# A change to a kernel

A Trainium2 kernel in Tile. Each change is traced through the code before it is run; then its result is given, and at the end why.

## The inputs

From the reference program:

~~~python
D_MODEL = 1024
BATCH = 1
SEQ = 512
DEPTH = 2
DEC_BATCH = 1
DEC_SEQ = 512
PAST_LEN = 128
HEAD_DIM = 64
ATTN_PATTERNS = ((128, 1), (512, 4), (2048, 16))
N_PATTERNS = len(ATTN_PATTERNS)
ATTN_HEADS_PER_GROUP = 4
N_ATTN_HEADS = N_PATTERNS * ATTN_HEADS_PER_GROUP
ATTN_WIDTH = N_ATTN_HEADS * HEAD_DIM
ATTN_OUT = ATTN_HEADS_PER_GROUP * HEAD_DIM
ALIBI_MAX_EXP = 8.0
HYENA_WIDTH = D_MODEL // 4
HYENA_BANDS = 16
HYENA_EMB = 2 * HYENA_BANDS + 1
HYENA_FFN = 64
HYENA_TARGET = 1e-2
HYENA_FAST_DECAY = 0.3
HYENA_SLOW_DECAY = 1.5
IN_PROJ_WIDTH = 3 * ATTN_WIDTH + 3 * HYENA_WIDTH
MIX_OUT_WIDTH = ATTN_OUT + HYENA_WIDTH
RWKV_HEAD = 64
RWKV_HEADS = D_MODEL // RWKV_HEAD
DECAY_LORA = max(32, int(round(1.8 * D_MODEL ** 0.5 / 32)) * 32)
AAA_LORA = max(32, int(round(1.8 * D_MODEL ** 0.5 / 32)) * 32)
GATE_LORA = max(32, int(round(0.6 * D_MODEL ** 0.8 / 32)) * 32)
D_FF = ((8 * D_MODEL) // 3 + 127) // 128 * 128
RMS_EPS = 1e-6
GN_EPS = 64e-5
~~~

The reference program's inputs, by name, type and shape:

~~~text
x_prompt: float32 [1, 512, 1024]
x_sample: float32 [1, 512, 1024]
c_prompt: float32 [1, 1024]
c_sample: float32 [1, 1024]
l0_ada_w: float32 [1024, 6144]
l0_ada_b: float32 [6144]
l0_norm1: float32 [1024]
l0_norm2: float32 [1024]
l0_w_in: float32 [1024, 3072]
l0_short_w: float32 [3, 768]
l0_short_b: float32 [768]
l0_filt_w1: float32 [33, 64]
l0_filt_b1: float32 [64]
l0_filt_w2: float32 [64, 64]
l0_filt_b2: float32 [64]
l0_filt_w3: float32 [64, 64]
l0_filt_b3: float32 [64]
l0_filt_w4: float32 [64, 512]
l0_filt_freq: float32 [64]
l0_filt_bias: float32 [256]
l0_w_out: float32 [512, 1024]
l0_ffn_up: float32 [1024, 5632]
l0_ffn_conv_w: float32 [3, 2816]
l0_ffn_conv_b: float32 [2816]
l0_ffn_down: float32 [2816, 1024]
l1_ada_w: float32 [1024, 6144]
l1_ada_b: float32 [6144]
l1_norm1: float32 [1024]
l1_norm2: float32 [1024]
l1_mu: float32 [6, 1024]
l1_w_r: float32 [1024, 1024]
l1_w_k: float32 [1024, 1024]
l1_w_v: float32 [1024, 1024]
l1_w_o: float32 [1024, 1024]
l1_w0: float32 [2, 1024]
l1_w1: float32 [2, 1024, 64]
l1_w2: float32 [2, 64, 1024]
l1_a0: float32 [2, 1024]
l1_a1: float32 [2, 1024, 64]
l1_a2: float32 [2, 64, 1024]
l1_g1: float32 [1024, 160]
l1_g2: float32 [160, 1024]
l1_k_k: float32 [1024]
l1_k_a: float32 [1024]
l1_r_k: float32 [16, 64]
l1_ln_w: float32 [1024]
l1_ln_b: float32 [1024]
l1_ffn_up: float32 [1024, 5632]
l1_ffn_conv_w: float32 [3, 2816]
l1_ffn_conv_b: float32 [2816]
l1_ffn_down: float32 [2816, 1024]
final_norm: float32 [1024]
~~~

## The kernel

This version passes the check below. Parts that the changes do not touch are left out, as marked.

~~~python
import itertools
import math
from contextlib import ExitStack
import concourse.bass as bass
import concourse.tile as tile
from concourse import mybir
F32 = mybir.dt.float32
F32R = mybir.dt.float32r
AF = mybir.ActivationFunctionType
ALU = mybir.AluOpType
AX = mybir.AxisListType
PSUM = bass.MemoryType.PSUM
DRAM = bass.MemoryType.DRAM
D = 1024
L = 512
NS = 2
T = NS * L
KC = D // 128
DFF = 2816
NF = DFF // 128
NIN = 24
LORA = 64
GL = 160
C = 32
GRAIN, BEHIND = 1, True
SPLIT, LAG = 4, 4
PW = [25, 40, 463, 20, 380, 20, 1800, 95, 50, 25, 10, 240, 21, 10, 435]
NCH = L // C
NPAIR = NCH // 2
VEC = {}
def _vec_layout():
    at = 0
    for name, n in (("adab0", 48), ("adab1", 48), ("n1_0", 8), ("n2_0", 8), ("n1_1", 8), ("n2_1", 8), ("fin", 8),
                    ("sw", 18), ("sb", 6), ("fbias", 2), ("cw0", 66), ("cb0", 22), ("cw1", 66), ("cb1", 22),
                    ("mu", 48), ("w0", 16), ("a0", 16), ("kk", 8), ("ka", 8), ("rk", 8), ("lnw", 8), ("lnb", 8),
                    ("fb1", 1), ("fb2", 1), ("fb3", 1), ("freq", 1), ("fw", 8), ("rest", 1)):
        VEC[name] = at
        at += n
    return at
NV = _vec_layout()
class K:
    def __init__(self, tc, a, outs):
        self.tc, self.nc, self.a, self.o = tc, tc.nc, a, outs
        self.ctx = ExitStack()
        self.side = ["left", "right"]
        self.grain, self.behind, self.last = KC, False, None
    def pool(self, name, bufs=1, space=None, ctx=None, side=None):
        kw = {} if space is None else {"space": space}
        if side:
            kw["side"] = side
        return (ctx or self.ctx).enter_context(self.tc.tile_pool(name=name, bufs=bufs, **kw))
    def ps(self, name="ps"):
        pool = self.psm[self.cur] or self.psl or self.psd
        return pool.tile([128, 512], F32, tag="pd" if pool is self.psd else "ps", name=name)
    def v(self, name, i=0, n=1):
        return self.vecs[:, VEC[name] + i:VEC[name] + i + n]
    def after(self, ins, prev):
        self.tc.add_manual_dep(ins.ins, prev.ins.name, mybir.DependencyInfo(mybir.DependencyClass.NoSync,
                               mybir.DependencyReason.DATA), reason="psum group order")
    def mm(self, *a, **k):
        return self.nc.tensor.matmul(*a, **k)
    def tr(self, *a, **k):
        return self.nc.tensor.transpose(*a, **k)
    @staticmethod
    def weave(*gens):
        live = [[0.0, g] for g in gens]
        while live:
            e = min(live, key=lambda e: e[0])
            r = next(e[1], None)
            if r is None:
                live.remove(e)
            else:
                e[0] += r + 1e-3
                yield r
    def load_w(self, src, nk, m=128, rows=128):
# ... lines 76 to 78 left out
        raw = self.wp.tile([128, 1024], F32, tag="wraw", bufs=2, name="wraw")[:rows, :n]
        nc.scalar.dma_start(raw, src)
        hi, lo = [], []
        for o in range(0, n, 512):
            w = min(512, n - o)
            h = pool.tile([128, 512], F32R, tag="whi", bufs=3, name="whi")[:rows, :w]
            nc.scalar.copy(h, raw[:, o:o + w])
            for p in range(0, w, 512):
                w2 = min(512, w - p)
                l = pool.tile([128, 512], F32R, tag="wlo", bufs=3, name="wlo")[:rows, :w2]
# ... lines 89 to 92 left out
    def mm3(self, out, w, x, first, last):
        nc = self.nc
        self.mm(out, w[0], x[0], start=first, stop=False)
        self.mm(out, w[0], x[1], start=False, stop=False)
        self.last = self.mm(out, w[1], x[0], start=False, stop=last)
    def dense(self, src, nk, xs, evac, m=128, before=()):
        wh, wl = self.load_w(src, nk, m)
        ps = self.psd.tile([128, 512], F32, tag="pd", name="pd")
        for k in range(nk):
            self.mm3(ps[:m], (wh[k], wl[k]), xs(k), k == 0, k == nk - 1)
            if (k + 1) % self.grain == 0 and k + 1 < nk:
                yield self.grain * 648
        yield from before
        evac(ps[:m])
        yield (nk % self.grain or self.grain) * 648
    def split(self, pool, src, shape, tag, bufs, hi_act=True, lo_eng=None):
        nc = self.nc
        hi = pool.tile(shape, F32R, tag=tag + "h", bufs=bufs, name=tag + "h")
        lo = pool.tile(shape, F32R, tag=tag + "l", bufs=bufs, name=tag + "l")
        if hi_act:
            nc.scalar.copy(hi, src)
        else:
            nc.vector.tensor_copy(hi, src)
        (lo_eng or nc.vector).tensor_tensor(lo, src, hi.bitcast(F32), ALU.subtract)
        return hi, lo
    def setup(self):
# ... lines 119 to 124 left out
        self.cT = cp.tile([128, KC, NS], F32, name="cT")
        nc.scalar.dma_start(self.cT, a["cT"])
        self.vecs = cp.tile([128, NV], F32, name="vecs")
        nc.scalar.dma_start(self.vecs, a["vecs"])
        self.ident = cp.tile([128, 128], F32, name="ident")
        nc.scalar.dma_start(self.ident, a["ident"])
        self.ones = cp.tile([128, 128], F32, name="ones")
        nc.vector.memset(self.ones, 1.0)
        self.mhalf = cp.tile([128, 8], F32, name="mhalf")
        nc.vector.memset(self.mhalf, -0.5)
        self.rc = [cp.tile([128, 4], F32, name=f"rc{s}") for s in range(NS)]
        self.c0 = ExitStack()
        self.sc = self.pool("sc", ctx=self.c0, side="right").tile([128, KC, 32], F32, name="sc")
# ... lines 138 to 142 left out
        for n, shape in (("feat", [33, 512]), ("filt_w1", [33, 64]), ("filt_w2", [64, 64]), ("filt_w3", [64, 64])):
            t = self.hf.tile(shape, F32, name=n)
            nc.scalar.dma_start(t, a[n])
            self.small.append(t)
        sg = cp.tile([128, KC, NS], F32, name="sg")
        nc.scalar.activation(sg, self.cT, AF.Sigmoid)
        nc.vector.tensor_tensor(self.sc[:, :, 0:NS], sg, self.cT, ALU.mult)
        self.ada = [cp.tile([128, 48, NS], F32, name=f"ada{l}") for l in range(2)]
        self.A, self.psm, self.psl, self.at, self.wq = {}, {}, None, {}, {}
        self.r = [cp.tile([128, L], F32, name=f"r{s}") for s in range(NS)]
        sd = lambda n, shape: self.dp.tile(shape, F32, name=n)
# ... lines 154 to 157 left out
    def xsrc(self, i, s):
        return self.a["xT"][:, :, s * L:s * L + L] if i == 0 else self.xd[i, s]
    def ada_params(self, l, order, side):
        nc = self.nc
        for g in order:
            with ExitStack() as ctx:
                ap = self.pool(f"ada{l}{g}", bufs=1, ctx=ctx, side=side)
                ps = self.ps()
                for j in range(4):
                    for h in range(4):
                        w = ap.tile([128, 2, 512], F32, tag="adaw", bufs=6 if (l, g) == (0, 0) else 3, name="adaw")
                        nc.sync.dma_start(w, self.a[f"adaw{l}"][g * 4 + j, :, h * 2:h * 2 + 2])
                        for k in range(2):
                            self.mm(ps[32 * j:32 * j + 32], self.sc[:, h * 2 + k], w[:, k], start=h + k == 0,
                                             stop=h * 2 + k == 7)
                        yield 2 * 230
                m = ap.tile([128, 512], F32, tag="adam", name="adam")
# ... lines 175 to 184 left out
    def mod_cols(self, l, which):
        nc = self.nc
        o = 24 * which
        if (l, which) not in self.A:
            A = self.cp.tile([128, KC, NS], F32, name=f"A{l}{which}")
            nv = self.v(f"n{which + 1}_{l}", 0, 8)
            for s in range(NS):
                nc.vector.scalar_tensor_tensor(A[:, :, s], self.ada[l][:, o + 8:o + 16, s], 1.0, nv, ALU.add, ALU.mult)
            self.A[l, which] = A
        return self.A[l, which], self.ada[l][:, o:o + 8]
    def load_x(self, pool, i, s):
        x = [pool.tile([128, L], F32, name=f"x{c}") for c in range(KC)]
        for c in range(KC):
            self.nc.sync.dma_start(x[c], self.xsrc(i, s)[:, c])
        return x
    def stat_add(self, s, c, x, sq):
        nc = self.nc
        if c == 0:
            nc.scalar.activation(self.r[s], x, AF.Square)
        else:
            t = sq()
            nc.scalar.activation(t, x, AF.Square)
            nc.vector.tensor_tensor(self.r[s], self.r[s], t, ALU.add)
    def stat_end(self, s):
        nc = self.nc
        yield 3000
        ps = self.psd.tile([128, 512], F32, tag="pd", name="pd")
# ... lines 212 to 219 left out
        ps = self.psd.tile([128, 512], F32, tag="pd", name="pd")
        self.mm(ps, self.ones, self.r[s], start=True, stop=True)
        nc.scalar.copy(self.r[s], ps)
        yield 4000
    def modnorm(self, l, which, s, x, tmp, pool=None, keep=None):
        nc = self.nc
        A, B = self.mod_cols(l, which)
        hs = {}
        for c in range(KC):
            t = tmp.tile([128, L], F32, tag="nt", bufs=2, name="nt")
            nc.vector.tensor_tensor(t, x[c], self.r[s], ALU.mult)
            h = t if keep is None else keep(c)
            nc.scalar.activation(h, t, AF.Identity, bias=B[:, c, s:s + 1], scale=A[:, c, s:s + 1])
            if keep is None:
                hs[c] = self.split(pool, t, [128, L], f"h{c}", 1, lo_eng=nc.gpsimd if c % 2 else None)
        return hs
    def residual(self, pool, src, dst, l, row, s, m, ps):
        nc = self.nc
        t = pool.tile([128, L], F32, tag="res", bufs=2, name="res")
        nc.sync.dma_start(t, src[:, m])
        nc.vector.scalar_tensor_tensor(t, ps, self.ada[l][:, row + m, s:s + 1], t, ALU.mult, ALU.add)
        nc.sync.dma_start(dst[:, m], t)
        self.stat_add(s, m, t, lambda: pool.tile([128, L], F32, tag="sq", name="sq"))
    def dwconv(self, t, ps, w, b):
        nc = self.nc
        nc.scalar.activation(t, ps, AF.Identity, bias=b, scale=w(1))
        nc.vector.scalar_tensor_tensor(t[:, 1:], ps[:, :L - 1], w(0), t[:, 1:], ALU.mult, ALU.add)
        nc.vector.scalar_tensor_tensor(t[:, :L - 1], ps[:, 1:], w(2), t[:, :L - 1], ALU.mult, ALU.add)
    def ffn(self, l, s, groups=(4, 4, 4, 4, 3, 3)):
        nc, a, side = self.nc, self.a, self.side[s]
        G0 = max(groups)
        with ExitStack() as ctx:
# ... lines 252 to 263 left out
            for G in groups:
                mids = []
                for j in range(j0, j0 + G):
                    act = tp.tile([128, L], F32, tag="fa", bufs=2, name="fa")
                    def evac_a(ps, j=j, act=act):
                        self.dwconv(act, ps, lambda i: self.v(f"cw{l}", i * NF + j), self.v(f"cb{l}", j))
                        nc.scalar.activation(act, act, AF.Gelu_apprx_tanh)
                    def evac_g(ps, j=j, act=act):
                        nc.vector.tensor_tensor(act, act, ps, ALU.mult)
                        mids.append(self.split(mp, act, [128, L], "mid", G0))
                    yield from self.dense(a[f"up{l}"][j], KC, xs, evac_a)
                    yield from self.dense(a[f"up{l}"][NF + j], KC, xs, evac_g)
                for m in range(KC):
                    def evac_d(ps, m=m):
                        nc.vector.scalar_tensor_tensor(x[m], ps, self.ada[l][:, 40 + m, s:s + 1], x[m], ALU.mult, ALU.add)
                        if j0 + G == NF:
                            if l == 0:
                                nc.sync.dma_start(self.xd[2, s][:, m], x[m])
                            self.stat_add(s, m, x[m], lambda: tp.tile([128, L], F32, tag="fa", bufs=2, name="sq"))
# ... lines 283 to 290 left out
    def perm(self, ap, g, b):
        if g == 0:
            return ap[:, b * 128:b * 128 + 128]
        return ap.rearrange("p (i r) -> p r i", r=4)[:, b]
    def unperm(self, ap, g):
        return ap if g == 0 else ap.rearrange("p (i r) -> p r i", r=4)
    def unperm_src(self, ap, g):
        return ap if g == 0 else ap.rearrange("p (r i) -> p r i", r=4)
    def hyena_filter(self):
        nc, a, tp = self.nc, self.a, self.hf
        dc = tp.tile([128, 4, 512], F32, name="dc")
        df = tp.tile([128, 4, 512], F32, name="df")
        w4 = tp.tile([64, 512], F32, name="w4")
        win = tp.tile([128, 4, 256], F32, name="win")
# ... lines 305 to 307 left out
        fb = tp.tile([64, 3], F32, name="fb")
# ... lines 309 to 316 left out
        MAGIC = 12582912.0
        for i, w in enumerate((w1, w2, w3)):
            ps = self.ps()
            self.mm(ps[:64], w, h, start=True, stop=True)
            z = tp.tile([64, 512], F32, tag="fz", name="fz")
            nc.scalar.activation(z, ps[:64], AF.Identity, bias=fb[:, i:i + 1], scale=fq)
            n = tp.tile([64, 512], F32, tag="fn", name="fn")
# ... lines 324 to 328 left out
            h = tp.tile([64, 512], F32, tag="fh", name="fh")
# ... lines 330 to 332 left out
        P = tp.tile([128, 4, 256], F32, name="P")
        Q = tp.tile([128, 4, 256], F32, name="Q")
        hw = tp.tile([128, 4, 2, 256], F32, name="hw")
# ... lines 336 to 345 left out
        one = tp.tile([128, 128], F32, name="one")
        nc.vector.memset(one, 1.0)
        ps = self.ps()
# ... lines 349 to 351 left out
        rn = tp.tile([128, 256], F32, name="rn")
# ... lines 353 to 356 left out
        alt = tp.tile([128, 4, 128], F32, name="alt")
# ... lines 358 to 360 left out
        F = tp.tile([128, 10, 256], F32, name="F")
        for part, (tab, src) in enumerate(((dc, P), (df, Q))):
# ... lines 363 to 380 left out
    def attention(self, s, hs, ap, op, then, early):
        nc, a = self.nc, self.a
        xs = lambda k: hs[k]
        nd = op.tile([128, 3, 4, 2, 4], F32, name="nd")
        z = op.tile([128, 516], F32, name="places")
        nc.sync.dma_start(z, a["places"])
        nm, den = nd[:, :, :, 0], nd[:, :, :, 1]
        rel = ap.tile([128, 640], F32, name="rel")
        nc.sync.dma_start(rel, a["rel"])
        O, V, qk = {}, {}, {}
        def project(g, hp):
            if hp == 0:
                V[g] = ap.tile([128, 4, 256], F32, tag="V", bufs=2, name="V")
                pv = [self.psd.tile([128, 512], F32, tag="pd", name="pv") for _ in range(2)]
# ... lines 395 to 409 left out
            for i, m in enumerate((g * 2 + hp, 6 + g * 2 + hp)):
                t = ap.tile([128, L], F32, tag=f"qk{i}", bufs=2, name=f"qk{i}")
# ... lines 412 to 421 left out
    def attend(self, ap, g, hp, qk, V, rel, nm, den, O, op):
# ... lines 423 to 425 left out
        for h in range(2):
# ... lines 427 to 431 left out
            if g == 0:
                for b in range(4):
# ... lines 434 to 437 left out
                    sb = ap.tile([128, 512], F32, tag="sb", bufs=3, name="sb")
# ... lines 439 to 444 left out
            else:
# ... lines 446 to 448 left out
                sb = ap.tile([128, 512], F32, tag="sb", bufs=3, name="sb")
# ... lines 450 to 456 left out
        t = op.tile([128, L], F32, tag=f"O{g}{hp}", name="O")
        nc.scalar.copy(self.unperm(t, g), self.unperm_src(ops, g))
        O[g, hp] = t
    def attend_blocks(self, ap, g, head, row, blocks, V, nm, den, ops, last):
        nc = self.nc
        for b, p, keys in blocks:
# ... lines 463 to 467 left out
            pt = ap.tile([128, 384], F32, tag="pt", bufs=2, name="pt")
# ... lines 469 to 479 left out
    def combine(self, s, ap, nd, z, O, out):
        nc = self.nc
        ps = self.ps()
# ... lines 483 to 489 left out
        t = [ap.tile([128, 4, 4], F32, name=f"cmb{i}") for i in range(2)]
        e, de = [ap.tile([128, 3, 4, 4], F32, name=f"cme{i}") for i in range(2)]
# ... lines 492 to 515 left out
    def hyena_in(self, s, hs, pool, tmp):
        nc = self.nc
        xs = lambda k: hs[k]
        x0 = [pool.tile([128, L], F32, name=f"hx{i}") for i in range(2)]
        z = [pool.tile([128, L], F32, name=f"hz{i}") for i in range(2)]
        for part, c in ((1, 0), (1, 1), (2, 0), (2, 1), (0, 0), (0, 1)):
            i = part * 2 + c
            def evac(ps):
                if part == 2:
                    t = tmp.tile([128, L], F32, tag="sb", bufs=3, name="hv")
                else:
                    t = (x0 if part == 0 else z)[c]
                self.dwconv(t, ps, lambda j: self.v("sw", j * 6 + i), self.v("sb", i))
                if part == 2:
                    nc.gpsimd.tensor_tensor(z[c], z[c], t, ALU.mult)
            yield from self.dense(self.a["win"][18 + i], KC, xs, evac)
        self.hy = x0, z
    def hyena_tables(self, tp):
        nc, a = self.nc, self.a
        dc = tp.tile([128, 4, 512], F32, name="dc")
        df = tp.tile([128, 4, 512], F32, name="df")
        di = tp.tile([128, 4, 512], F32, name="di")
        F = tp.tile([128, 10, 256], F32, name="F")
        for t, n in ((dc, a["dftc"]), (df, a["dftf"]), (F, self.specd), (di, a["dfti"])):
            nc.sync.dma_start(t, n)
        return dc, df, di, F
    def hyena_conv(self, s, x0, z, mixed, mixp, side, tables):
        nc, a = self.nc, self.a
        with ExitStack() as ctx:
# ... lines 545 to 547 left out
            zt = tp.tile([128, 4, 256], F32, name="zt")
# ... lines 549 to 554 left out
            YR = tp.tile([128, 4, 256], F32, name="YR")
            YS = tp.tile([128, 4, 256], F32, name="YS")
            for f in range(4):
# ... lines 558 to 562 left out
                FR, FS = F[:, f], F[:, 4 + f]
                FR0, FS0 = (F[:, 8], F[:, 9]) if f == 0 else (FR, FS)
                t1 = tp.tile([128, 2, 256], F32, tag="hy1", name="hy1")
# ... lines 566 to 572 left out
            for c in range(2):
# ... lines 574 to 579 left out
                t = tp.tile([128, L], F32, tag="hyo", name="hyo")
# ... lines 581 to 584 left out
    def stats0(self, s):
        tp = self.stp
        for c in range(KC):
            x = tp.tile([128, L], F32, tag="x", bufs=2, name="x")
            self.nc.sync.dma_start(x, self.xsrc(0, s)[:, c])
            self.stat_add(s, c, x, lambda: tp.tile([128, L], F32, tag="sq", bufs=2, name="sq"))
            yield 500
        yield from self.stat_end(s)
    def mixer0(self, s):
        nc, a, side = self.nc, self.a, self.side[s]
        with ExitStack() as ctx:
# ... lines 596 to 598 left out
            att = [zp.tile([128, L], F32, name=f"att{i}") for i in range(2)]
            tables, c4 = [], ctx.enter_context(ExitStack())
            with ExitStack() as c1:
                hp = self.pool(f"h{s}", ctx=c1, side=side)
                with ExitStack() as c2:
                    x = self.load_x(self.pool(f"x0{s}", ctx=c2, side=side), 0, s)
                    tmp = self.pool(f"nrm{s}", ctx=c2, side=side)
                    if s == 0:
                        for c in range(KC):
                            self.stat_add(s, c, x[c], lambda: tmp.tile([128, L], F32, tag="sq", bufs=2, name="sq"))
# ... lines 609 to 632 left out
    def mixer1(self, s):
        nc, a, side = self.nc, self.a, self.side[s]
        with ExitStack() as ctx:
# ... lines 636 to 645 left out
            for c in range(KC):
                t = tp.tile([128, L], F32, tag="yl", bufs=2, name="yl")
# ... lines 648 to 653 left out
    def rw_project(self, s, ctx):
        nc, a, side = self.nc, self.a, self.side[s]
        sc = lambda key, c: self.rwd[key, s][c]
        mp = self.pool(f"xm{s}", ctx=ctx, side=side)
        hsel = mp.tile([128, 2, 32], F32, name="hsel")
        nc.sync.dma_start(hsel, a["hsel"])
        ka2 = mp.tile([128, KC], F32, name="ka2")
        nc.vector.tensor_scalar(ka2, self.v("ka", 0, KC), -2.0, 2.0, ALU.mult, ALU.add)
        rn = mp.tile([128, L], F32R, name="rn")
# ... lines 663 to 669 left out
        mu1 = hp.tile([128, 6 * KC], F32, name="mu1")
        nc.vector.tensor_scalar(mu1, self.v("mu", 0, 6 * KC), -1.0, 1.0, ALU.mult, ALU.add)
        mu2 = hp.tile([128, 6 * KC], F32, name="mu2")
        nc.vector.tensor_scalar(mu2, self.v("mu", 0, 6 * KC), 0.5, None, ALU.mult)
        h = [hp.tile([128, L + 2], F32, name=f"hp{c}") for c in range(KC)]
        A, B = self.mod_cols(1, 0)
# ... lines 676 to 683 left out
        xx, xs = [], {}
        def neighbours(c, pool, tag, bufs):
            n = pool.tile([128, L], F32, tag=tag, bufs=bufs, name="xmn")
            nc.gpsimd.tensor_tensor(n, h[c][:, 0:L], h[c][:, 2:L + 2], ALU.add)
            return n
        def differences(pool):
            for c in range(KC):
                n = neighbours(c, pool, f"xx{c}", 1)
                nc.vector.scalar_tensor_tensor(n, n, 0.5, h[c][:, 1:L + 1], ALU.mult, ALU.subtract)
                xx.append(n)
                yield 1200
        def mix(i):
            for c in range(KC):
                j = i * KC + c
                t = o1.tile([128, L], F32, tag="xmf", bufs=2, name="xmf")
                if xx:
                    nc.vector.scalar_tensor_tensor(t, xx[c], self.v("mu", j), h[c][:, 1:L + 1], ALU.mult, ALU.add)
                else:
                    n = neighbours(c, o1, "t1", 2)
                    nc.scalar.activation(t, h[c][:, 1:L + 1], AF.Copy, scale=mu1[:, j:j + 1])
                    nc.vector.scalar_tensor_tensor(t, n, mu2[:, j:j + 1], t, ALU.mult, ALU.add)
                xs[c] = self.split(mp, t, [128, L], "xm", 8, lo_eng=nc.gpsimd if xx and c % 2 else None)
                yield 900
        def new(tag, bufs=2, pool=None):
            return (pool or o1).tile([128, L], F32, tag=tag, bufs=bufs, name=tag)
        def put(key, c, t):
            nc.sync.dma_start(sc(key, c), t)
        def get(key, c, tag, **kw):
            t = new(tag, **kw)
            nc.sync.dma_start(t, sc(key, c))
            return t
        if s == 0:
            yield from differences(self.pool(f"xx{s}", ctx=c1, side=side))
        pn = self.psd.tile([128, 512], F32, tag="pd", name="pn")
# ... lines 718 to 720 left out
        def k_evac(ps, c):
            while late:
                late.pop()()
            t = new("t1")
            nc.scalar.copy(t, ps)
            put("k", c, t)
            sq = new("t1")
            nc.scalar.activation(sq, ps, AF.Square, scale=self.v("kk", c))
            q = slice(c // 2 * 32, c // 2 * 32 + 32)
            late.append(lambda: self.mm(pn[q], hsel[:, c % 2], sq, start=c % 2 == 0, stop=c % 2 == 1))
        def r_evac(ps, c):
            t = new("t1")
            nc.scalar.copy(t, ps)
            put("r", c, t)
        def wide(name, evac, before):
            now = dict(xs)
            for c in range(KC):
                yield from self.dense(a[name][c], KC, lambda k: now[k], lambda ps: evac(ps, c), before=before if c == KC - 1 else ())
# ... lines 739 to 744 left out
        hi = o1.tile([128, L], F32R, tag="t1", bufs=2, name="rnh")
# ... lines 746 to 750 left out
        for n, key, nxt in (("a", "la1", 1), ("w", "lw1", 5), ("g", "lg1a", None), ("g", "lg1b", 3)):
            m = 32 if key == "lg1b" else 128
            def evac(ps):
# ... lines 754 to 758 left out
                for d in range(1 if n == "g" else 2):
                    st = o2.tile([128, L], F32R, name=f"{key}{d}")
# ... lines 761 to 773 left out
        blk = o1.tile([128, 128], F32, name="blkp")
        nc.sync.dma_start(blk, a["blk"])
        hselt = o1.tile([128, 2, 128], F32R, name="hselt")
# ... lines 777 to 780 left out
        def bonus(c, t, k):
            p2 = self.ps()
            self.mm(p2, blk, k, start=True, stop=True)
            nc.vector.tensor_tensor(k, t, p2, ALU.mult)
            put("bon", c, k)
        for c in range(KC):
# ... lines 787 to 796 left out
            nc.vector.scalar_tensor_tensor(kk, k, self.v("kk", c), p2, ALU.mult, ALU.mult)
# ... lines 798 to 830 left out
            mean = o1.tile([128, 8], F32, tag="vm", bufs=2, name="vm")
# ... lines 832 to 839 left out
    def rw_loop(self, s, ctx):
        nc, a = self.nc, self.a
        P = lambda n, b=1: self.pool(f"{n}{s}", bufs=b, ctx=ctx, side=self.side[s])
        self.psl = self.psm[s] = self.pool(f"psl{s}", bufs=3, space=PSUM, ctx=ctx, side=self.side[s])
        px = self.pool(f"pxu{s}", bufs=1, space=PSUM, ctx=ctx, side=self.side[s])
        rc = P("rwc")
        self.rmask = rc.tile([128, 2, 64], F32, name="rmask")
        nc.sync.dma_start(self.rmask, a["rmask"])
        self.smask = rc.tile([128, L], F32, name="smask")
        nc.sync.dma_start(self.smask, a["smask"])
        self.ka1 = rc.tile([128, KC], F32, name="ka1")
        nc.vector.tensor_scalar(self.ka1, self.v("ka", 0, KC), -1.0, 1.0, ALU.mult, ALU.add)
        self.pin, self.tmp, self.per = P("pin"), P("tmp"), P("per", 2)
        NU = 2 * KC
        NW = NU + NCH // LAG - 1
        self.X = px.tile([128, 2, 512], F32, name="X")
        nc.vector.memset(self.X, 0.0)
        self.G = rc.tile([128, (NW + 1) * LAG, 2, 2], F32, name="G")
        nc.gpsimd.memset(self.G, 0.0)
        self.Sg = self.per.tile([128, 2, 2, 64], F32, tag="Sg", bufs=1, name="Sg")
        nc.gpsimd.memset(self.Sg, 0.0)
        self.S = None
        st = [dict(u=u, c=u // 2, d=u % 2) for u in range(NU)]
        for u in range(NU):
            st[u]["own"] = st[u - u % 2]
        front = [self.rw_front(s, st[u]) for u in range(NU)] + [iter(())] * 3
        back = [self.rw_back(s, st[u]) for u in range(NU)] + [iter(())] * 3
        for g in (front[0], back[0], front[1]):
# ... lines 868 to 889 left out
    def rw_front(self, s, st):
        nc = self.nc
        c, d, own = st["c"], st["d"], st["own"]
        kap = math.exp(-0.5)
        tmp, pin, per = self.tmp, self.pin, self.per
        ch = lambda ap: ap.rearrange("p (n t) -> p n t", t=C)
        eo = lambda ap: ap.rearrange("p n (k e) -> p n k e", e=SPLIT)
        def spread(ap):
            v = ap.rearrange("p n (e k) -> p n k e", e=SPLIT)
            return v if d else v[:, :, ::-1, ::-1]
        tiles = lambda tag, n, shape: [per.tile(shape, F32, tag=f"{tag}{i}", bufs=3 + i * (4 // n) + 4 // n - 1, name=tag) for i in range(n)]
        def load(key, tag):
            t = pin.tile([128, L], F32, tag=tag, name="ld_" + tag)
            nc.sync.dma_start(t, self.rwd[key, s][c])
            return t
        cs, al = load(f"sg{d}", "sg"), load(f"a{d}", "al")
        if d == 0:
            st["r"], st["kk"], st["k"] = load("r", "r"), load("kk", "kk"), load("k", "k")
        yield 0
        rev = slice(None, None, -1 if d else 1)
        nc.vector.tensor_tensor_scan(cs[:, rev], self.smask, cs[:, rev], 0.0, ALU.mult, ALU.add)
        yield 0
        E = tmp.tile([128, NCH, C + 1], F32, tag="E", name="E")
        one = C if d else 0
        nc.gpsimd.memset(E[:, :, one:one + 1], 1.0)
        nc.scalar.activation(E[:, :, slice(0, C) if d else slice(1, C + 1)], ch(cs), AF.Exp, scale=-kap)
        em = tmp.tile([128, L], F32, tag="em", name="em")
        nc.scalar.activation(em, cs, AF.Exp, scale=kap)
        yield 0
        nc.gpsimd.tensor_copy(self.gate_of(st, 0, NCH), E[:, ::-1, 0] if d else E[:, :, C])
        BK = tmp.tile([128, NCH, 2, C], F32, tag="big", bufs=2, name="BK")
        nc.vector.tensor_tensor(spread(BK[:, :, 0]), eo(ch(al)), eo(ch(own["kk"])), ALU.mult)
        nc.vector.tensor_tensor(spread(BK[:, :, 0]), spread(BK[:, :, 0]), eo(ch(em)), ALU.mult)
        nc.scalar.activation(al, al, AF.Identity, bias=self.ka1[:, c:c + 1], scale=self.v("ka", c))
        yield 0
        AR = st["AR"] = tiles("AR", 4, [128, 4, 2, C])
        inc = slice(0, C) if d else slice(1, C + 1)
        exc = slice(1, C + 1) if d else slice(0, C)
        for p in range(4):
            g = 3 - p if d else p
            sl = slice(4 * g, 4 * g + 4)
            nc.vector.tensor_tensor(spread(AR[p][:, :, 0]), eo(ch(own["kk"])[:, sl]), eo(E[:, sl, exc]), ALU.mult)
            nc.vector.tensor_tensor(AR[p][:, :, 1], ch(own["r"])[:, sl], E[:, sl, inc], ALU.mult)
        nc.gpsimd.tensor_tensor(BK[:, :, 1], ch(al), ch(own["k"]), ALU.mult)
        nc.vector.tensor_tensor(BK[:, :, 1], BK[:, :, 1], ch(em), ALU.mult)
        ar = lambda n: AR[3 - n // 4 if d else n // 4][:, n % 4].rearrange("p b t -> p (b t)")
        yield 0
        Am = st["Am"] = tiles("Am", 2, [128, 2, 4, 64])
        s1 = self.dp.tile([32, C, C], F32, tag="inv1", bufs=2, name="inv1")
        ps = [self.ps() for _ in range(2)]
        for g in range(2):
# ... lines 941 to 947 left out
            for h in range(2):
                nc.vector.tensor_tensor(Am[x][:, h], ps[h].rearrange("p (j x) -> p j x", j=NPAIR)[:, 4 * g:4 * g + 4],
                                        self.rmask[:, d, None, :].to_broadcast([128, 4, 64]), ALU.mult)
            yield 0
        flat = st["flat"] = [t.rearrange("p h j x -> p (h j) x") for t in Am]
        for x in range(2):
            for q in range(2):
                o = q * 16 + x * 8
                nc.sync.dma_start(s1[o:o + 8].rearrange("u s t -> s u t"), flat[x][q * 64:q * 64 + 32, :, 0:C])
        TBK = st["TBK"] = tiles("TBK", 4, [128, 2, 128])
# ... lines 958 to 966 left out
        U = st["U"] = tmp.tile([128, C, C], F32, tag="big", bufs=2, name="U")
        W = st["W"] = tmp.tile([128, C, C // SPLIT], F32, tag="W", bufs=2, name="W")
# ... lines 969 to 972 left out
    def gate_of(self, st, m0, m1):
        return self.G[:, LAG * st["u"] + m0:LAG * st["u"] + m1, st["d"], st["c"] % 2]
    def rw_back(self, s, st):
        nc = self.nc
        per, tmp = self.per, self.tmp
        c, d, own, U, W, AR, flat = (st[n] for n in ("c", "d", "own", "U", "W", "AR", "flat"))
        s2 = self.dp.tile([32, C, C], F32, tag="inv2", bufs=2, name="inv2")
        K = C // SPLIT
        U4, W4 = (x.rearrange("p (e k) c -> p e k c", e=SPLIT) for x in (U, W))
        for j in range(C - 1):
            k, e = j // SPLIT, j % SPLIT
            shape = [128, SPLIT, K - k, k + 1]
            w = tmp.tile([128, 80], F32, tag="sub", bufs=2, name="sub")[:, :SPLIT * (K - k) * (k + 1)].rearrange("p (e k c) -> p e k c", e=SPLIT, k=K - k)
            nc.vector.tensor_tensor(w, U4[:, :, k:, e * K + k:e * K + k + 1].to_broadcast(shape),
                                    W4[:, e:e + 1, k:k + 1, 0:k + 1].to_broadcast(shape), ALU.mult)
            nc.vector.tensor_tensor(W4[:, :, k:, 0:k + 1], W4[:, :, k:, 0:k + 1], w, ALU.add)
            if j % 8 == 7:
                yield 0
        for e in range(SPLIT):
            nc.sync.dma_start(s2[:, :, e * (C // SPLIT):(e + 1) * (C // SPLIT)], W[e * 32:e * 32 + 32])
        yield 0
        for x in range(2):
            for q in range(2):
                o = q * 16 + x * 8
                nc.sync.dma_start(flat[x][q * 64:q * 64 + 32, :, 0:C], s2[o:o + 8].rearrange("u s k -> s u k"))
        for p in range(4):
            m0 = max(1, 4 * p)
            v = AR[p][:, 3 - m0 % 4::-1] if d else AR[p][:, m0 % 4:]
            v = v.rearrange("p n b t -> p n (b t)")
            n = 4 * p + 4 - m0
            nc.gpsimd.tensor_tensor(v, v, self.gate_of(st, m0 - 1, m0 - 1 + n)[:, :, None].to_broadcast([128, n, 2 * C]), ALU.mult)
        if d == 0:
            own["UV"] = []
            st["Y"] = per.tile([128, 4, 128], F32, tag="Y", bufs=3, name="Y")
        UV = per.tile([128, NPAIR // 2, 128], F32, tag=f"UV{d}", bufs=3 - d, name="UV")
        own["UV"].append(UV)
        for u in range(4):
            dst = UV[(u % 2) * 64 + 32:(u % 2) * 64 + 64].rearrange("p (i u) c -> p i u c", u=2)[:, :, u // 2]
            nc.sync.dma_start(dst, self.rwd["v", s][c, u * 32:u * 32 + 32, d * 256:d * 256 + 256].rearrange("p (i c) -> p i c", i=2))
        yield 0
    def rw_steps(self, w, live):
        nc, per, X = self.nc, self.per, self.X
        H = [slice(h * 64, h * 64 + 64) for h in range(2)]
        UV = lambda st, j: st["own"]["UV"][j // 4][:, j % 4]
        gate = []
        begun = set()
        def mm(out, bank, half, wt, x, stop):
            i = self.mm(out, wt, x, start=(bank, half) not in begun, stop=stop, skip_group_check=True)
            begun.add((bank, half))
            if self.behind and gate and self.last is not None:
                self.after(i, self.last)
            gate.clear()
        for i in range(LAG):
# ... lines 1026 to 1038 left out
            for st, m, d, g, n, j, q in us:
                for h in range(2):
                    if m:
                        mm(X[H[q], h, sv(g)], h, q, st["AR"][m // 4][H[h], n % 4].rearrange("p b t -> p (b t)"), self.S[H[h], d, g], False)
            for h in range(2):
                for st, m, d, g, n, j, q in us:
                    vr = slice(q * 64 + 32, q * 64 + 64)
                    mm(X[H[q], h, sv(g)], h, q, st["Am"][m // 8][vr, h, j % 4], UV(st, j)[vr, H[h]], True)
            xs = per.tile([128, 2, 2, 64], F32, tag="xs", bufs=1, name="xs")
            nc.scalar.activation(xs, X[:, :, V0:V0 + 128].rearrange("p h (g v) -> p h g v", g=2), AF.Copy, scale=-1.0)
            yield PW[6] * (1 if w < 2 * KC else PW[7 + 4 - len(us)] / 100)
            gate.append(1)
            for h in range(2):
                for st, m, d, g, n, j, q in us:
                    ur = slice(q * 64, q * 64 + 32)
                    mm(X[ur, h, uu(g)], h, q, st["Am"][m // 8][ur, h, j % 4, 0:C], xs[ur, h, g], True)
            for st, m, d, g, n, j, q in us:
                ur = slice(q * 64, q * 64 + 32)
                dst = UV(st, j)[ur].rearrange("p (h v) -> p h v", h=2)
                nc.scalar.copy(dst, X[ur, :, uu(g)])
            yield PW[6] * (1 if w < 2 * KC else PW[7 + 4 - len(us)] / 100)
            gate.append(1)
            for h in range(2):
                for st, m, d, g, n, j, q in us:
                    ur = slice(q * 64, q * 64 + 32)
                    mm(X[q * 64 + 32:q * 64 + 64, h, sv(g)], h, q, st["Am"][m // 8][ur, h, j % 4, C:], UV(st, j)[ur, H[h]], True)
            for st, m, d, g, n, j, q in us:
                for h in range(2):
                    if m < NCH - 1:
                        mm(X[H[h], d, ss(g)], d, h, st["TBK"][m // 4][H[q], n % 4 // 2, H[h]], UV(st, j)[H[q], H[h]], True)
            S = self.S = per.tile([128, 2, 2, 64], F32, tag="S", bufs=1, name="S")
            nc.vector.tensor_tensor(S, X[:, :, 384:512].rearrange("p d (g v) -> p d g v", g=2), self.Sg, ALU.add)
            Sg = self.Sg = per.tile([128, 2, 2, 64], F32, tag="Sg", bufs=1, name="Sg")
            nc.gpsimd.tensor_tensor(Sg, S, self.G[:, tau, :, :, None].to_broadcast([128, 2, 2, 64]), ALU.mult)
            if i == LAG - 1:
                u = w + 1
                nc.gpsimd.memset(Sg[:, u % 2, u // 2 % 2], 0.0)
            for st, m, d, g, n, j, q in us:
                dst = st["own"]["Y"][(n % 4) * 32:(n % 4) * 32 + 32, n // 4].rearrange("p (h v) -> p h v", h=2)
                src = X[q * 64 + 32:q * 64 + 64, :, sv(g)]
                if (n > NCH - 1 - n + LAG) == (d == 0):
                    nc.vector.tensor_tensor(dst, dst, src, ALU.add)
                else:
                    nc.scalar.copy(dst, src)
            yield PW[6] * (1 if w < 2 * KC else PW[7 + 4 - len(us)] / 100)
    def rw_post(self, c, s, st):
        nc, tmp = self.nc, self.tmp
        Y = st["Y"]
        def load(key):
            t = tmp.tile([128, L], F32, tag="g", name=key)
            nc.sync.dma_start(t, self.rwd[key, s][c])
            return t
        bon = load("bon")
        y8 = Y.rearrange("p i (h v) -> p (i h) v", h=2)
        sq = tmp.tile([128, 8, 64], F32, tag="em", name="psq")
        nc.scalar.activation(sq, y8, AF.Square)
        var = tmp.tile([128, 8], F32, tag="pvar", name="pvar")
# ... lines 1096 to 1100 left out
        ps = self.ps()
# ... lines 1102 to 1104 left out
        nc.scalar.activation(y, ps, AF.Identity, bias=self.v("lnb", c), scale=self.v("lnw", c))
# ... lines 1106 to 1111 left out
    def thread(self, s):
        yield from self.mixer0(s)
        yield "ffn0"
        yield from self.ffn(0, s)
        yield "mixer1"
        yield from self.mixer1(s)
        yield "ffn1"
        yield from self.ffn(1, s)
        yield "end"
    def extra(self, *gens):
        for g in gens:
            yield from g
        yield "end"
# ... lines 1125 to 1167 left out
def _blocks(np, w, m):
    k, n = w.shape
    return np.ascontiguousarray(w.reshape(k // 128, 128, n // m, m).transpose(2, 1, 0, 3))
def layout(np, i):
# ... lines 1172 to 1177 left out
    vec = np.zeros((128, NV), np.float32)
    def put(name, arr, rows=128):
        arr = np.asarray(arr).reshape(-1, rows)
        vec[:rows, VEC[name]:VEC[name] + arr.shape[0]] = arr.T
# ... lines 1182 to 1228 left out
def constants(np):
    o = {}
    f = np.float32
    FAR = f(1e32)
# ... lines 1233 to 1272 left out
    for d in range(2):
        tok = lambda rev: (31 - np.arange(32)) if rev and d == 0 else np.arange(32)
        for bk in range(2):
            for ar in range(2):
# ... lines 1277 to 1279 left out
                if ar == 0 and SPLIT == 4:
                    t_ = t_.reshape(32 // SPLIT, SPLIT).T.reshape(1, 32)
                before = s_ < t_ if d == 0 else s_ > t_
                m[d, bk, :, ar] = (-1.0 if bk + ar == 0 else 1.0) * (before | ((s_ == t_) & (ar == 1)))
    o["rmask"] = np.ascontiguousarray(np.concatenate([m, m], 1).reshape(2, 128, 64).transpose(1, 0, 2))
    eye = np.eye(C, dtype=f).reshape(C, SPLIT, C // SPLIT).transpose(1, 0, 2).reshape(SPLIT, 1, C * C // SPLIT)
    o["weye"] = np.ascontiguousarray(np.broadcast_to(eye, (SPLIT, 128 // SPLIT, C * C // SPLIT)).reshape(128, C * C // SPLIT))
    sm = np.ones((128, L), f)
    sm[:, ::C] = 0
    o["smask"] = sm
    return o
def build(tc, a, o):
    k = K(tc, a, o)
    k.program()
def kernel(**inputs):
# ... lines 1295 to 1299 left out
    a = {n: nc.dram_tensor("in_" + n, v.shape, mybir.dt.from_np(v.dtype), kind="ExternalInput").ap() for n, v in arrays.items()}
    o = {"yT": nc.dram_tensor("out_yT", (128, KC, T), F32, kind="ExternalOutput").ap()}
# ... lines 1302 to 1307 left out
~~~

## The check

Each version is built for the chip and then run in the instruction-level simulator with its race detector on. The run must end, and the outputs must be finite and agree with the reference within bounds. A version can fail by a data race, a semaphore race, a deadlock, NaN or inf, wrong values, a read of memory that it has not written, or a refusal by the build. The simulator fills memory that was never written with NaN and refuses most reads of bytes that still belong to an earlier tile. Tile gives a tile its slot at its first write; tiles of one tag take their slots in the order in which the code first writes them, while other ready work may be reordered; a deadlock over slots is found when the kernel is built. The race detector takes semaphore waits and drains, with what follows from them, as order. Queue order serves between TensorE's matmuls and transposes, except in the row-tile case below; on another engine it does not order a compute instruction's write after an earlier compute instruction's read, whatever the distance. It also counts as data races, when nothing orders them, two engines on one PSUM bank and 32-partition quadrant, reads included; two matmuls from different row tiles of one tiling mode into one bank and quadrant; and two Pool instructions in which different Q7 cores both read or both write the same 16 partitions, the cores being counted from each operand's start partition. A wait on an engine's compute instruction covers its earlier compute instructions. Most reads of SBUF or PSUM bytes last written under another tensor's name are refused, padding included.

## Change 1, to the kernel above

~~~diff
--- before.py
+++ after.py
@@ -163,14 +163,13 @@
             with ExitStack() as ctx:
                 ap = self.pool(f"ada{l}{g}", bufs=1, ctx=ctx, side=side)
                 ps = self.ps()
-                for j in range(4):
-                    for h in range(4):
-                        w = ap.tile([128, 2, 512], F32, tag="adaw", bufs=6 if (l, g) == (0, 0) else 3, name="adaw")
-                        nc.sync.dma_start(w, self.a[f"adaw{l}"][g * 4 + j, :, h * 2:h * 2 + 2])
-                        for k in range(2):
-                            self.mm(ps[32 * j:32 * j + 32], self.sc[:, h * 2 + k], w[:, k], start=h + k == 0,
-                                             stop=h * 2 + k == 7)
-                        yield 2 * 230
+                for k in range(KC):
+                    w = ap.tile([128, 4, 512], F32, tag="adaw", bufs=3, name="adaw")
+                    for h in range(2):
+                        nc.sync.dma_start(w[:, h * 2:h * 2 + 2], self.a[f"adaw{l}"][g * 4 + h * 2:g * 4 + h * 2 + 2, :, k].rearrange("j p c -> p j c"))
+                    for j in range(4):
+                        self.mm(ps[32 * j:32 * j + 32], self.sc[:, k], w[:, j], start=k == 0, stop=k == KC - 1, skip_group_check=True)
+                    yield 4 * 230
                 m = ap.tile([128, 512], F32, tag="adam", name="adam")
                 nc.scalar.copy(m, ps)
                 tp = self.ps()
@@ -843,7 +842,7 @@
         self.psl = self.psm[s] = self.pool(f"psl{s}", bufs=3, space=PSUM, ctx=ctx, side=self.side[s])
         px = self.pool(f"pxu{s}", bufs=1, space=PSUM, ctx=ctx, side=self.side[s])
         rc = P("rwc")
-        self.rmask = rc.tile([128, 2, 64], F32, name="rmask")
+        self.rmask = rc.tile([128, 2, 2, 64], F32, name="rmask")
         nc.sync.dma_start(self.rmask, a["rmask"])
         self.smask = rc.tile([128, L], F32, name="smask")
         nc.sync.dma_start(self.smask, a["smask"])
@@ -859,7 +858,7 @@
         self.Sg = self.per.tile([128, 2, 2, 64], F32, tag="Sg", bufs=1, name="Sg")
         nc.gpsimd.memset(self.Sg, 0.0)
         self.S = None
-        st = [dict(u=u, c=u // 2, d=u % 2) for u in range(NU)]
+        st = [dict(u=u, c=u // 2, d=u % 2, a=u // 2 % 2, r=1 - u // 2 % 2) for u in range(NU)]
         for u in range(NU):
             st[u]["own"] = st[u - u % 2]
         front = [self.rw_front(s, st[u]) for u in range(NU)] + [iter(())] * 3
@@ -889,7 +888,7 @@
         yield 0
     def rw_front(self, s, st):
         nc = self.nc
-        c, d, own = st["c"], st["d"], st["own"]
+        c, d, own, ia, ir = (st[n] for n in ("c", "d", "own", "a", "r"))
         kap = math.exp(-0.5)
         tmp, pin, per = self.tmp, self.pin, self.per
         ch = lambda ap: ap.rearrange("p (n t) -> p n t", t=C)
@@ -904,7 +903,7 @@
             return t
         cs, al = load(f"sg{d}", "sg"), load(f"a{d}", "al")
         if d == 0:
-            st["r"], st["kk"], st["k"] = load("r", "r"), load("kk", "kk"), load("k", "k")
+            st["rr"], st["kk"], st["k"] = load("r", "r"), load("kk", "kk"), load("k", "k")
         yield 0
         rev = slice(None, None, -1 if d else 1)
         nc.vector.tensor_tensor_scan(cs[:, rev], self.smask, cs[:, rev], 0.0, ALU.mult, ALU.add)
@@ -918,8 +917,8 @@
         yield 0
         nc.gpsimd.tensor_copy(self.gate_of(st, 0, NCH), E[:, ::-1, 0] if d else E[:, :, C])
         BK = tmp.tile([128, NCH, 2, C], F32, tag="big", bufs=2, name="BK")
-        nc.vector.tensor_tensor(spread(BK[:, :, 0]), eo(ch(al)), eo(ch(own["kk"])), ALU.mult)
-        nc.vector.tensor_tensor(spread(BK[:, :, 0]), spread(BK[:, :, 0]), eo(ch(em)), ALU.mult)
+        nc.vector.tensor_tensor(spread(BK[:, :, ia]), eo(ch(al)), eo(ch(own["kk"])), ALU.mult)
+        nc.vector.tensor_tensor(spread(BK[:, :, ia]), spread(BK[:, :, ia]), eo(ch(em)), ALU.mult)
         nc.scalar.activation(al, al, AF.Identity, bias=self.ka1[:, c:c + 1], scale=self.v("ka", c))
         yield 0
         AR = st["AR"] = tiles("AR", 4, [128, 4, 2, C])
@@ -928,10 +927,10 @@
         for p in range(4):
             g = 3 - p if d else p
             sl = slice(4 * g, 4 * g + 4)
-            nc.vector.tensor_tensor(spread(AR[p][:, :, 0]), eo(ch(own["kk"])[:, sl]), eo(E[:, sl, exc]), ALU.mult)
-            nc.vector.tensor_tensor(AR[p][:, :, 1], ch(own["r"])[:, sl], E[:, sl, inc], ALU.mult)
-        nc.gpsimd.tensor_tensor(BK[:, :, 1], ch(al), ch(own["k"]), ALU.mult)
-        nc.vector.tensor_tensor(BK[:, :, 1], BK[:, :, 1], ch(em), ALU.mult)
+            nc.vector.tensor_tensor(spread(AR[p][:, :, ia]), eo(ch(own["kk"])[:, sl]), eo(E[:, sl, exc]), ALU.mult)
+            nc.vector.tensor_tensor(AR[p][:, :, ir], ch(own["rr"])[:, sl], E[:, sl, inc], ALU.mult)
+        nc.gpsimd.tensor_tensor(BK[:, :, ir], ch(al), ch(own["k"]), ALU.mult)
+        nc.vector.tensor_tensor(BK[:, :, ir], BK[:, :, ir], ch(em), ALU.mult)
         ar = lambda n: AR[3 - n // 4 if d else n // 4][:, n % 4].rearrange("p b t -> p (b t)")
         yield 0
         Am = st["Am"] = tiles("Am", 2, [128, 2, 4, 64])
@@ -947,13 +946,13 @@
             x = 1 - g if d else g
             for h in range(2):
                 nc.vector.tensor_tensor(Am[x][:, h], ps[h].rearrange("p (j x) -> p j x", j=NPAIR)[:, 4 * g:4 * g + 4],
-                                        self.rmask[:, d, None, :].to_broadcast([128, 4, 64]), ALU.mult)
+                                        self.rmask[:, ia, d, None, :].to_broadcast([128, 4, 64]), ALU.mult)
             yield 0
         flat = st["flat"] = [t.rearrange("p h j x -> p (h j) x") for t in Am]
         for x in range(2):
             for q in range(2):
                 o = q * 16 + x * 8
-                nc.sync.dma_start(s1[o:o + 8].rearrange("u s t -> s u t"), flat[x][q * 64:q * 64 + 32, :, 0:C])
+                nc.sync.dma_start(s1[o:o + 8].rearrange("u s t -> s u t"), self.place(flat[x], q, ia)[:, :, ia * C:ia * C + C])
         TBK = st["TBK"] = tiles("TBK", 4, [128, 2, 128])
         for x in range(2):
             ps = self.ps()
@@ -972,10 +971,13 @@
         yield 0
     def gate_of(self, st, m0, m1):
         return self.G[:, LAG * st["u"] + m0:LAG * st["u"] + m1, st["d"], st["c"] % 2]
+    @staticmethod
+    def place(ap, q, i):
+        return ap[q * 64 + i * 32:q * 64 + i * 32 + 32]
     def rw_back(self, s, st):
         nc = self.nc
         per, tmp = self.per, self.tmp
-        c, d, own, U, W, AR, flat = (st[n] for n in ("c", "d", "own", "U", "W", "AR", "flat"))
+        c, d, ia, ir, own, U, W, AR, flat = (st[n] for n in ("c", "d", "a", "r", "own", "U", "W", "AR", "flat"))
         s2 = self.dp.tile([32, C, C], F32, tag="inv2", bufs=2, name="inv2")
         K = C // SPLIT
         U4, W4 = (x.rearrange("p (e k) c -> p e k c", e=SPLIT) for x in (U, W))
@@ -994,7 +996,7 @@
         for x in range(2):
             for q in range(2):
                 o = q * 16 + x * 8
-                nc.sync.dma_start(flat[x][q * 64:q * 64 + 32, :, 0:C], s2[o:o + 8].rearrange("u s k -> s u k"))
+                nc.sync.dma_start(self.place(flat[x], q, ia)[:, :, ia * C:ia * C + C], s2[o:o + 8].rearrange("u s k -> s u k"))
         for p in range(4):
             m0 = max(1, 4 * p)
             v = AR[p][:, 3 - m0 % 4::-1] if d else AR[p][:, m0 % 4:]
@@ -1007,7 +1009,7 @@
         UV = per.tile([128, NPAIR // 2, 128], F32, tag=f"UV{d}", bufs=3 - d, name="UV")
         own["UV"].append(UV)
         for u in range(4):
-            dst = UV[(u % 2) * 64 + 32:(u % 2) * 64 + 64].rearrange("p (i u) c -> p i u c", u=2)[:, :, u // 2]
+            dst = self.place(UV, u % 2, ir).rearrange("p (i u) c -> p i u c", u=2)[:, :, u // 2]
             nc.sync.dma_start(dst, self.rwd["v", s][c, u * 32:u * 32 + 32, d * 256:d * 256 + 256].rearrange("p (i c) -> p i c", i=2))
         yield 0
     def rw_steps(self, w, live):
@@ -1042,7 +1044,7 @@
                         mm(X[H[q], h, sv(g)], h, q, st["AR"][m // 4][H[h], n % 4].rearrange("p b t -> p (b t)"), self.S[H[h], d, g], False)
             for h in range(2):
                 for st, m, d, g, n, j, q in us:
-                    vr = slice(q * 64 + 32, q * 64 + 64)
+                    vr = slice(q * 64 + st["r"] * 32, q * 64 + st["r"] * 32 + 32)
                     mm(X[H[q], h, sv(g)], h, q, st["Am"][m // 8][vr, h, j % 4], UV(st, j)[vr, H[h]], True)
             xs = per.tile([128, 2, 2, 64], F32, tag="xs", bufs=1, name="xs")
             nc.scalar.activation(xs, X[:, :, V0:V0 + 128].rearrange("p h (g v) -> p h g v", g=2), AF.Copy, scale=-1.0)
@@ -1050,18 +1052,18 @@
             gate.append(1)
             for h in range(2):
                 for st, m, d, g, n, j, q in us:
-                    ur = slice(q * 64, q * 64 + 32)
-                    mm(X[ur, h, uu(g)], h, q, st["Am"][m // 8][ur, h, j % 4, 0:C], xs[ur, h, g], True)
+                    ur = slice(q * 64 + st["a"] * 32, q * 64 + st["a"] * 32 + 32)
+                    mm(X[ur, h, uu(g)], h, q, st["Am"][m // 8][ur, h, j % 4, st["a"] * C:st["a"] * C + C], xs[ur, h, g], True)
             for st, m, d, g, n, j, q in us:
-                ur = slice(q * 64, q * 64 + 32)
+                ur = slice(q * 64 + st["a"] * 32, q * 64 + st["a"] * 32 + 32)
                 dst = UV(st, j)[ur].rearrange("p (h v) -> p h v", h=2)
                 nc.scalar.copy(dst, X[ur, :, uu(g)])
             yield PW[6] * (1 if w < 2 * KC else PW[7 + 4 - len(us)] / 100)
             gate.append(1)
             for h in range(2):
                 for st, m, d, g, n, j, q in us:
-                    ur = slice(q * 64, q * 64 + 32)
-                    mm(X[q * 64 + 32:q * 64 + 64, h, sv(g)], h, q, st["Am"][m // 8][ur, h, j % 4, C:], UV(st, j)[ur, H[h]], True)
+                    ur = slice(q * 64 + st["a"] * 32, q * 64 + st["a"] * 32 + 32)
+                    mm(self.place(X, q, st["r"])[:, h, sv(g)], h, q, st["Am"][m // 8][ur, h, j % 4, st["r"] * C:st["r"] * C + C], UV(st, j)[ur, H[h]], True)
             for st, m, d, g, n, j, q in us:
                 for h in range(2):
                     if m < NCH - 1:
@@ -1075,7 +1077,7 @@
                 nc.gpsimd.memset(Sg[:, u % 2, u // 2 % 2], 0.0)
             for st, m, d, g, n, j, q in us:
                 dst = st["own"]["Y"][(n % 4) * 32:(n % 4) * 32 + 32, n // 4].rearrange("p (h v) -> p h v", h=2)
-                src = X[q * 64 + 32:q * 64 + 64, :, sv(g)]
+                src = self.place(X, q, st["r"])[:, :, sv(g)]
                 if (n > NCH - 1 - n + LAG) == (d == 0):
                     nc.vector.tensor_tensor(dst, dst, src, ALU.add)
                 else:
@@ -1281,7 +1283,8 @@
                     t_ = t_.reshape(32 // SPLIT, SPLIT).T.reshape(1, 32)
                 before = s_ < t_ if d == 0 else s_ > t_
                 m[d, bk, :, ar] = (-1.0 if bk + ar == 0 else 1.0) * (before | ((s_ == t_) & (ar == 1)))
-    o["rmask"] = np.ascontiguousarray(np.concatenate([m, m], 1).reshape(2, 128, 64).transpose(1, 0, 2))
+    m = np.stack([m, m[:, ::-1, :, ::-1]])
+    o["rmask"] = np.ascontiguousarray(np.concatenate([m, m], 2).reshape(2, 2, 128, 64).transpose(2, 0, 1, 3))
     eye = np.eye(C, dtype=f).reshape(C, SPLIT, C // SPLIT).transpose(1, 0, 2).reshape(SPLIT, 1, C * C // SPLIT)
     o["weye"] = np.ascontiguousarray(np.broadcast_to(eye, (SPLIT, 128 // SPLIT, C * C // SPLIT)).reshape(128, C * C // SPLIT))
     sm = np.ones((128, L), f)
~~~

### Trace

1. The hunks, in order.
- `ada_params`: the loop becomes k-outer, j-inner. `adaw` becomes [128,4,512] with bufs 3 and is filled by two DMAs. Four accumulation groups interleave in one PSUM bank `ps`, with `skip_group_check=True`.
- `rmask` grows to [128,2,2,64].
- `st` gains `a=u//2%2` and `r=1-a`.
- `rw_front`: unpacks `ia`, `ir`; the loaded tile is renamed `"rr"`; the halves of `BK` and `AR` are indexed by `ia`/`ir`; the mask is `rmask[:, ia, d]`; the `s1` store goes through `place`.
- `place(ap,q,i)`: partitions `q*64+i*32` to +32.
- `rw_back`: the `s2` reload and the `UV` load use `place`.
- `rw_steps`: `vr`, `ur`, the `Am` columns, the `X` outputs and `src` follow `a`/`r`.
- `constants`: the mask is stacked with a flipped copy.

2. `ada_params`, data. The old read was `adaw[g*4+j, :, k]` against `sc[:, k]`. The new tile holds `w[:, h*2+j']` = `adaw[g*4+h*2+j', :, k]`, so `w[:, j]` = `adaw[g*4+j, :, k]`. At k=0, 3 and 7 the operand pair is the same as before. The two DMAs write disjoint halves and together fill the tile. The last dim is 512 contiguous floats.

3. `ada_params`, PSUM. Can `start` on group j=1 clear the bits of group j=0? The outputs are `ps[32*j:32*j+32]`, one quadrant each. The Trainium skill's "PSUM — Partial Sum Buffer" states that a first matmul clears only the quadrants it writes, and that groups in different quadrants of a bank are independent. All four contract over 128 partitions of `sc`, so they use one row tile. Each group has start at k=0 and stop at k=7, and the sums stay intact.

4. `ada_params`, space. A slot is 4×512×4 = 8 KiB. For (0,0) the old total was 6×4 = 24 KiB and the new one is 3×8 = 24 KiB. For every other (l,g) it goes from 12 to 24 KiB. `rmask` adds 512 bytes per stream. `program` is left out, so the SBUF total cannot be formed. A growth of 12 KiB in a kernel with finely tuned `bufs` remains an open risk.

5. Names. `st["r"]` is now an integer and the tile is `own["rr"]`, written at d==0 and read in the `AR` line. `own` is `st[u - u%2]`, which has the same c and hence the same `a`. The shared `own["UV"]` layout is therefore consistent for both directions.

6. Mask. `m` is [d,bk,32,ar,32]. `m[:, ::-1, :, ::-1]` swaps bk and ar together, which matches `BK[:, :, ia]` for rows and `AR[..., ia]` for columns. After the stack the axes are [a,d,bk,s,ar,t]. Concatenating on axis 2 gives bk=4, the reshape gives [a,d,128,64], and `transpose(2,0,1,3)` gives [p,a,d,64]. This agrees with `rmask[:, ia, d, None, :]`. The block sent to `s1` for ia=1 is partitions q*64+32..q*64+63, columns 32:64, and it is reloaded at the same place.

7. `rw_steps`, values. For a=1:
- The first groups write `X[H[q], h, sv(g)]` with columns [r-part, a-part].
- `vr` = q*64..q*64+31 is where `UV` was loaded by `place(UV, u%2, ir)`.
- `ur` = q*64+32..q*64+63 serves `Am`, `xs` and the output alike.
- The copy fills `UV[ur]`, so all of `UV[H[q]]` is written before the `TBK` matmul.
- `TBK` comes from `BK` in omitted lines 958 to 966, and a plain transpose would carry the swap along.

For the written-bits, `begun` is keyed by (bank, half). The first matmul per key is one of the 64-partition outputs, `X[H[q], ...]` or `X[H[h], ...]`, which covers both quadrants as before. Lines 1026 to 1038, which define `us`, `sv` and `uu`, are left out. The printed indices show no wrong value.

8. `rw_steps`, row tiles. The row tile is the start partition of the stationary and moving operands. The output quadrant is the start partition of the output. Several units are live in one step: `us` has up to 4 entries (`PW[7 + 4 - len(us)]`), and `S` is indexed `[d, g]`, matching `G[..., st["d"], st["c"] % 2]`. So g is `c % 2`, which equals `a`. Both values of g are live together in the middle waves.

The `vr` loop, for fixed h:
- Old: every unit with a given q read partitions q*64+32 and wrote `X[H[q], h, sv(g)]`. Units with equal q shared one row tile. Units with different q wrote different halves.
- New: a unit with a=0 reads from q*64+32 and a unit with a=1 reads from q*64. Both have K=32 and M=64, so they share one tiling mode. Both write bank h of `X`, partitions `H[q]`, the same two quadrants, and differ only in the columns `sv(0)` and `sv(1)`.

Can two units with different g have the same q? With four units and q in {0,1}, at least two share a q. Unit u starts at step `LAG*u`, so offsets are multiples of 4 and the chunk parity depends only on d. The `dst` of `UV` places chunk quarter u at half `u % 2`. Units u and u+2 have the same d, different c parity, and m differing by 8, which gives the same q. For example, u=0 (a=0) and u=2 (a=1) are live together once unit 2 starts. Their `vr` matmuls come from row tiles q*64+32 and q*64 and land in one bank and quadrant.

9. Does anything order that pair? They are neighbours on TensorE inside `for st, ... in us`. The only explicit edge is `self.after(i, self.last)`, which is NoSync, points at a matmul from outside `rw_steps`, and is added only for the first matmul after a gate. `X` is one tile, and no other engine's access lies between the two until the `xs` activation after the loop. A wait that the second matmul has for its `Am` or `UV` operand points at earlier producers, not at the first matmul. The Trainium skill's "PSUM — Partial Sum Buffer" states that different row tiles may not access one bank at once, that software must synchronise them, and that disjoint columns do not help. Queue order does not serve across row tiles, so the pair is unordered.

10. The remaining loops.
- `ur` into `X[ur, h, uu(g)]`: row tile and output quadrant coincide, so different row tiles hit different quadrants, with no conflict.
- `place(X, q, r)` with rows `ur`: a=0 goes from row q*64 to quadrant q*64+32, and a=1 goes from row q*64+32 to quadrant q*64, which are distinct quadrants. Against the preceding `ur` group, the operand `UV[ur]` waits on the ScalarE copy out of `X`, which follows those matmuls.
- ScalarE and VectorE reads of `X` stay within one tile, where same-bank pairs of two engines are serialised.

11. Weighing. The `vr` pair of steps 8 and 9 is a conflict on every schedule once units 0 and 2 overlap. The SBUF growth of step 4 would be met earlier, at build, but it is only possible and cannot be summed. The values look consistent. The forecast is a data race: two matmuls from different row tiles into one bank and quadrant of `X`.

Verdict before the run: it fails with a data race (chance of passing: 14 in 100).

### Result

The version failed with a data race.

~~~text
PsumBankConflict: PSUM bank conflict (core 0): PE WRITE(X_10798) and the earlier PE WRITE(X_10798) both use PSUM bank 6, partitions 0-31, and nothing orders them: the earlier instruction is PE instruction #6110 and engine PE is only synchronized with PE instructions through #6096. PSUM collision: two Tensor Engine matmuls from different row tiles (stationary operands at SBUF partitions 32 and 0, tiling mode 32x64) write the same PSUM bank quadrant (partitions 0-63 and 0-63) without ordering. The PE array runs different row tiles of one tiling mode concurrently; on trn2 this is NRT error 1004 (PSUM_COLLISION) at 4 or more fp32 columns per matmul and silently wrong sums at 1-2 columns.
Prior Instruction I-12412 :  PE Matmult out=[dt.float32@X_10798_set:[[1024, 64], [1, 64]]] in=[dt.float32@UV_11672_set+16384:[[512, 32], [1, 64]], dt.float32@Am_10913_set+16384:[[512, 32], [1, 64]]] start_tensor_calc=False stop_tensor_calc=True tile_size=(32, 64) tile_position=(32, 0) 
Current Instruction I-12414 :  PE Matmult wait:S[DMAHW0_49]>=1120 out=[dt.float32@X_10798_set+64:[[1024, 64], [1, 64]]] in=[dt.float32@UV_12129_set:[[512, 32], [1, 64]], dt.float32@Am_11721_set:[[512, 32], [1, 64]]] start_tensor_calc=False stop_tensor_calc=True tile_size=(32, 64) tile_position=(0, 0) 
~~~

## Trying a fix

Steps 8 and 9 found this: matmuls I-12412 and I-12414 are the `vr` pair, row tiles 32 and 0, columns `sv(0)` and `sv(1)` of `X` in bank 6. A semaphore wait between the two g would repair it; splitting the `xs` activation supplies one without extra PSUM.

~~~diff
--- before.py
+++ after.py
@@ -1043,10 +1043,12 @@
                     if m:
                         mm(X[H[q], h, sv(g)], h, q, st["AR"][m // 4][H[h], n % 4].rearrange("p b t -> p (b t)"), self.S[H[h], d, g], False)
-            for h in range(2):
-                for st, m, d, g, n, j, q in us:
-                    vr = slice(q * 64 + st["r"] * 32, q * 64 + st["r"] * 32 + 32)
-                    mm(X[H[q], h, sv(g)], h, q, st["Am"][m // 8][vr, h, j % 4], UV(st, j)[vr, H[h]], True)
             xs = per.tile([128, 2, 2, 64], F32, tag="xs", bufs=1, name="xs")
-            nc.scalar.activation(xs, X[:, :, V0:V0 + 128].rearrange("p h (g v) -> p h g v", g=2), AF.Copy, scale=-1.0)
+            for gv in range(2):
+                for h in range(2):
+                    for st, m, d, g, n, j, q in us:
+                        if g == gv:
+                            vr = slice(q * 64 + st["r"] * 32, q * 64 + st["r"] * 32 + 32)
+                            mm(X[H[q], h, sv(g)], h, q, st["Am"][m // 8][vr, h, j % 4], UV(st, j)[vr, H[h]], True)
+                nc.scalar.activation(xs[:, :, gv], X[:, :, V0 + gv * 64:V0 + gv * 64 + 64], AF.Copy, scale=-1.0)
             yield PW[6] * (1 if w < 2 * KC else PW[7 + 4 - len(us)] / 100)
             gate.append(1)
~~~

The g=0 activation reads both banks of `X`, so it waits for all g=0 `vr` matmuls; the g=1 matmuls write those banks and wait for that read. Equal g and q mean one row tile. No space is added. The new risks are a read while g=1 sums are still open in the bank, and a value fault in left-out lines that the conflict hid. Both seem small, so a pass is likely. Chance of passing: 82 in 100.

The patched version passed the check.

The run confirms that the wait orders the pair, that reading between open sums is accepted and that values and space hold; the patched version was not run on a chip. It cures the fault and keeps the swapped placement. It gives up the overlap of the g=0 and g=1 `vr` matmuls, even between different q, where no wait was needed. That equal g means equal `a` rests on left-out lines defining `us`. A wait is one repair and not the only one: outputs in different PSUM banks for the two g would also keep the row tiles apart.

## Why change 1 failed

The message and the Trainium skill's "PSUM — Partial Sum Buffer" agree on the rule: TensorE writes from different row tiles of one tiling mode into one bank and quadrant need synchronising, even on disjoint columns. Before the change, `vr = slice(q * 64 + 32, q * 64 + 64)` gave all units of one q the same row tile, so queue order sufficed. At 64 fp32 columns the page gives error 1004, so a chip is harmed too.

The trace in hindsight. Step 8 decided it, and step 9 found nothing ordering the pair. Step 9 called the two matmuls neighbours; the message numbers them I-12412 and I-12414, so they need not be adjacent, and the conflict does not depend on it.

Step 8 inferred g = `c % 2` and equal q for units u and u+2, though the lines defining `us` are left out. The message bears out two such matmuls on one half of `X` but names no units.

The SBUF doubt of step 4 was settled by the first run, since the build succeeded. The patched version's pass settles the rest: the values hold, including the transpose that step 7 assumed for `TBK`, and the loops that step 10 cleared bring no further conflict.

To carry over. When a change makes a matmul operand's start partition depend on the unit, list row tile, tiling mode, PSUM bank and output quadrants for it and for every TensorE matmul, adjacent or not, that no wait or explicit drain separates from it. Two row tiles of one mode on one bank and quadrant conflict even on disjoint columns, unless a wait or an explicit drain orders them.
